# A change to a kernel

A Trainium2 kernel in raw Bass. Each change is traced through the code before it is run; then its result is given, and at the end why.

## The inputs

From the reference program:

~~~python
D_MODEL = 1024
BATCH = 1
SEQ = 512
DEPTH = 1
DEC_BATCH = 8
DEC_SEQ = 1
PAST_LEN = 4096
PAGE_SIZE = 128
SB_HEADS = 8
SB_HEAD_DIM = 64
SB_WIDTH = SB_HEADS * SB_HEAD_DIM
SB_BLOCK = 128
SB_BIAS_HI = -2.0
SB_BIAS_LO = -10.0
GLA_HEADS = 4
GLA_DK = 64
GLA_DV = 128
GLA_KW = GLA_HEADS * GLA_DK
GLA_VW = GLA_HEADS * GLA_DV
GLA_GATE_RANK = 16
GLA_GATE_TAU = 16.0
GLA_CHUNK = 64
PEER_HEADS = 8
PEER_N_KEYS = 128
PEER_N_EXPERTS = PEER_N_KEYS * PEER_N_KEYS
PEER_TOPK = 16
PEER_QDIM = 256
PEER_HALF = PEER_QDIM // 2
PEER_BLOCK = 256
PLE_DIM = 256
RMS_EPS = 1e-6
_IN_SIZES = (SB_WIDTH, SB_WIDTH, SB_WIDTH,
             GLA_KW, GLA_KW, GLA_VW, GLA_VW,
             GLA_GATE_RANK,
             D_MODEL, D_MODEL)
IN_COLS = sum(_IN_SIZES)
_IN_SPLITS = tuple(int(s) for s in np.cumsum(_IN_SIZES)[:-1])
kernel_name = 'hybrid_stickbreak_gla_peer_step'
~~~

The reference program's inputs, by name, type and shape:

~~~text
x_prompt: float32 [1, 512, 1024]
x_sample: float32 [8, 1, 1024]
p_prompt: float32 [1, 1, 512, 256]
p_sample: float32 [1, 8, 1, 256]
cache_k: float32 [1, 320, 128, 8, 64]
cache_v: float32 [1, 320, 128, 8, 64]
state_gla: float32 [1, 8, 4, 64, 128]
page_table: int32 [8, 32]
norm1_g: float32 [1, 1024]
w_in: float32 [1, 1024, 5136]
b_gate: float32 [1, 2, 1024]
qa_norm_g: float32 [1, 64]
ka_norm_g: float32 [1, 64]
sb_bias: float32 [1, 8]
w_alpha: float32 [1, 16, 256]
b_alpha: float32 [1, 256]
ob_norm_g: float32 [1, 128]
w_up_a: float32 [1, 512, 1024]
w_up_b: float32 [1, 512, 1024]
w_o: float32 [1, 1024, 1024]
norm2_g: float32 [1, 1024]
w_peer_q: float32 [1, 1024, 2048]
peer_sub_keys: float32 [1, 8, 2, 128, 128]
expert_u: float32 [1, 16384, 1024]
expert_v: float32 [1, 16384, 1024]
norm3_g: float32 [1, 1024]
w_ple: float32 [1, 256, 1024]
w_ple_gate: float32 [1, 1024, 1024]
~~~

## The kernel

This version passes the check below. Parts that the changes do not touch are left out, as marked.

~~~python
from contextlib import ExitStack
import numpy as np
import concourse.bass as bass
from concourse import mybir
F32 = mybir.dt.float32
U32 = mybir.dt.uint32
I32 = mybir.dt.int32
ALU = mybir.AluOpType
ACT = mybir.ActivationFunctionType
AX = mybir.AxisListType
P = 128
D = 1024
KD = D // P
SEQ = 512
NB = 8
T = SEQ + NB
HALF = T // 2
HALVES = ((0, HALF), (HALF, T))
NT = SEQ // P
ROWS = [P] * NT + [NB]
H = 8
HD = 64
GH = 4
GDK, GDV = 64, 128
CHUNK = 64
NCH = SEQ // CHUNK
RANK = 16
TAU = 16.0
PAGES = 32
PAGE_ROW = H * HD
PAGE_COLS = 32
PH = 8
NKEYS = 128
TOPK = 16
SEL = PH * TOPK
PLE = 256
EPS = 1e-6
NEG = -1e30
LOWEST = -3.0e38
Y_BANKS = ((2, 3), (0, 1))
RING_K = 8
PRODS = 4
RING_V = 8
KEYS_BANK = (6, 7, 0, 1)
V_EARLY = 4
V_BANK = (4, 5, 7, 6, 6, 7, 6, 7)
FOLD_AT = {0: 4, 3: 5, 6: 6}
STD_BUF = (0, 1, 0, 1, 2, 3, 4, 0)
RING_W = 4
RING_G = 8
SEGMENTS = 8
SEG = SEL // RING_G // SEGMENTS
S_QA, S_KA, S_QB, S_KB, S_VA, S_VB, S_RB, S_GA, S_GB = 0, 4, 8, 10, 12, 16, 20, 24, 32
S_UP, S_WO, S_PQ, S_END = 40, 48, 56, 72
CONSTS = {}
def _consts():
    i, j = np.arange(P)[:, None], np.arange(P)[None, :]
    pieces = [
        ("ident", i == j),
        ("mean_model", np.full((P, P), 1.0 / D)),
        ("mean_head", (i // HD == j // HD) / float(HD)),
        ("mean_gdv", np.full((P, P), 1.0 / GDV)),
        ("neg_tri", -1.0 * (i >= j)),
        ("neg_ones", np.full((P, P), -1.0)),
        ("neg_mask", NEG * (i >= j)),
        ("keep_mask", i < j),
        ("gla_mask", (i <= j) & (i // CHUNK == j // CHUNK)),
        ("chunk_reset", np.broadcast_to(np.arange(SEQ) % CHUNK != 0, (P, SEQ))),
# ... lines 69 to 76 left out
    at = 0
# ... lines 78 to 81 left out
N_CONST = _consts().shape[1]
V_G1, V_QG, V_KG, V_BA, V_BG, V_OG, N_VEC = 0, 8, 9, 10, 12, 28, 29
class Steps:
    def __init__(self, eng, own):
        self.eng, self.own, self.count, self.last = eng, own, {}, None
    def also(self, op, *args, signal=None, **kw):
        sem = signal if signal is not None else self.own
        key = sem.name
        self.count[key] = self.count.get(key, 0) + 1
        op(*args, **kw).then_inc(sem, 1)
        self.last = (sem, self.count[key])
    def settle(self):
        if self.last is not None:
            self.eng.wait_ge(*self.last)
    def then(self, op, *args, signal=None, **kw):
        self.settle()
        self.also(op, *args, signal=signal, **kw)
def lay(start, sizes):
    out = {}
    for name, n in sizes:
        out[name] = (start, start + n)
        start += n
    return out, start
def build(nc, A):
    with ExitStack() as ctx:
        COLS = 53200
        arena = ctx.enter_context(nc.sbuf_tensor("arena", [P, COLS], F32))
        bank = [ctx.enter_context(nc.psum_tensor(f"bank{i}", [P, 512], F32))[:, :] for i in range(8)]
        def sem(name):
            return ctx.enter_context(nc.semaphore(name))
        def sems(name, n):
            return [sem(f"{name}{i}") for i in range(n)]
        kept, at = lay(0, [("consts", N_CONST), ("vecs", 32), ("wring", RING_W * 1024)])
# ... lines 115 to 142 left out
        def view(name):
            a, b = maps[name]
            return arena[:, a:b]
        def cst(name):
            a, b = CONSTS[name]
            return arena[:, maps["consts"][0] + a:maps["consts"][0] + b]
        vecs = view("vecs")
        ident = cst("ident")
# ... lines 151 to 153 left out
        vab = view("vab").rearrange("p (t c) -> p t c", t=5)
        h1 = vab
        srb = view("srb").rearrange("p (m t) -> p m t", m=4)
        qk = view("qk").rearrange("p (m t) -> p m t", m=8)
# ... lines 158 to 162 left out
        bias_row = view("rowh")
# ... lines 164 to 168 left out
        tmp = view("tmp")
# ... lines 170 to 178 left out
        yaT = arena[:, a0:a0 + 4 * T].rearrange("p (m t) -> p m t", m=4)
# ... lines 180 to 225 left out
        def end_buffers(t):
            return (fin_samples, x3_samples, (0, 1), (2, 3)) if t == NT else (fin, xn3T, (4, 5), (6, 7))
# ... lines 228 to 230 left out
        scratch_s = nc.dram_tensor("scratch_scores", (NB, 16 * NKEYS), F32, kind="Internal").ap()
        scratch_v = nc.dram_tensor("scratch_best", (NB, 16 * TOPK), F32, kind="Internal").ap()
        scratch_i = nc.dram_tensor("scratch_places", (NB, 16 * TOPK), U32, kind="Internal").ap()
        scratch_e = nc.dram_tensor("scratch_expert", (NB, SEL), U32, kind="Internal").ap()
        scratch_g = nc.dram_tensor("scratch_gate", (NB, SEL), F32, kind="Internal").ap()
        scratch_x = nc.dram_tensor("scratch_x", (NB, D), F32, kind="Internal").ap()
        items = []
        ends = {}
        def tile_items(s, kind, j):
            for half in range(2):
                items.append((kind, j, half))
            ends[s] = len(items)
        for j in range(8):
            tile_items(S_QA + j, "qk", j)
        AB_ITEM = len(items)
# ... lines 246 to 248 left out
        ALPHA_ITEM = len(items)
# ... lines 250 to 253 left out
        RB_ITEM = len(items)
        for j in range(4):
            tile_items(S_RB + j, "rb", j)
        GATE_ITEM = len(items)
        for j in range(16):
            tile_items(S_GA + j, "gate", j)
        N_ITEMS = len(items)
# ... lines 261 to 281 left out
        z_ready, att_l, att_r, att_sp, acc_ready, att_w, y_ready, y_taken = (
            sem(n) for n in ("z_ready", "att_l", "att_r", "att_sp", "acc_ready", "att_w", "y_ready", "y_taken"))
        v_masked, v_done, v_taken = sem("v_masked"), sem("v_done"), sem("v_taken")
# ... lines 285 to 299 left out
        def w_free(s):
            if s < S_UP:
                if s in ends:
                    return proj_ready, ends[s]
                base = {S_VA: 0, S_VB: 3}[S_VA if s < S_VB else S_VB]
                return kstep, base + (s - (S_VA if s < S_VB else S_VB)) + 1
            if s < S_WO:
                return up_ready, 4 * (s - S_UP + 1)
            if s < S_PQ:
                n = s - S_WO
                return (wo_ready, 5 * (n // 4 + 1)) if n % 4 == 3 else (kstep, 6 + 3 * (n // 4) + n % 4 + 1)
            return pq_ready, 2 * (s - S_PQ + 1)
        block = ctx.enter_context(nc.Block())
        @block.sync
        def _(sp):
# ... lines 315 to 319 left out
            sp.dma_start(alw, A["w_alpha"]).then_inc(wab_landed, 16)
            sp.dma_start(bias_row, A["sb_bias"].partition_broadcast(P)).then_inc(wab_landed, 16)
            def stream(a, b):
                for s in range(a, b):
                    if s >= RING_W:
                        sp.wait_ge(*w_free(s - RING_W))
                    sp.dma_start(wring[:, s % RING_W], A["w_stream"][s]).then_inc(w_in_slot[s % RING_W], 16)
            stream(0, S_RB + RING_W)
            sp.wait_ge(qk_done, 8)
            sp.dma_start(A["new_kT"].rearrange("(m p) t -> p m t", p=P), qk[:, 4:8]).then_inc(out_done, 16)
            sp.wait_ge(proj_taken, ALPHA_ITEM + 4 + 5)
            sp.dma_start(A["new_v"][0:SEQ].rearrange("(t p) c -> p t c", p=P), vab[:, 0:NT, 0:512]).then_inc(out_done, 16)
            sp.dma_start(A["new_v"][SEQ:T], vab[0:NB, NT, 0:512]).then_inc(out_done, 16)
            stream(S_RB + RING_W, S_UP)
            sp.wait_ge(table_landed, 16)
# ... lines 335 to 350 left out
            sp.dma_start(A["gla_sample"], sstate).then_inc(out_done, 16)
            sp.wait_ge(y_ready, 4)
            sp.wait_ge(out_done, 16 * 5)
            sp.wait_ge(v_done, NB)
# ... lines 355 to 389 left out
            for t in range(NT + 1):
                sp.wait_ge(y_out, t + 1)
                R = ROWS[t]
# ... lines 393 to 395 left out
        def _(pool):
# ... lines 397 to 399 left out
            def load_page(ring, cache, landed, page, s):
                pool.dma_start(ring[:, s, :], cache[bass.ds(page, 1)].rearrange("a p n -> (a p) n")).then_inc(landed[s], 16)
# ... lines 402 to 413 left out
            for t in range(NT):
                pool.wait_ge(sel_ready, t + 1)
                with pool.Fori(0, SEL // RING_G) as i:
                    for g in range(4):
                        pool.wait_ge(g_used, i * 4 + (t * 64 + g + 1))
                        pair = slot_idx[:, 2 * g:2 * g + 2]
                        rows = expert[:, t, bass.ds(i * 8 + 2 * g, 2)]
                        pool.tensor_tensor(pair, rows, zero_u, ALU.add).then_inc(idx_copied, 1)
                        pool.wait_ge(idx_copied, i * 4 + (t * 64 + g + 1))
                        pool.tensor_tensor(idx_guard, pair, zero_u, ALU.add)
# ... lines 424 to 432 left out
        def _(act):
            c = Steps(act, act_steps)
            A_ = nc.scalar.activation
# ... lines 436 to 443 left out
            def take(i):
# ... lines 445 to 456 left out
                elif kind in ("va", "vb"):
                    o = 0 if kind == "va" else 512
                    R = ROWS[j]
# ... lines 460 to 464 left out
            def squares(j):
                if j >= 2:
                    act.wait_ge(qkmean, 2 * (j - 1))
                for half, (a, b) in enumerate(HALVES):
                    if half == 0:
                        c.settle()
                    c.also(A_, qk_sq[:, j % 2, a:b], qk[:, j, a:b], ACT.Square, signal=qksq)
            def roots(j):
                if j in (2, 3, 7):
                    act.wait_ge(qk_done, {2: 1, 3: 2, 7: 3}[j])
                for half, (a, b) in enumerate(HALVES):
                    act.wait_ge(qkmean, 2 * j + half + 1)
                    c.also(A_, qk_std[:, STD_BUF[j], a:b], bank[6 + half][:, 0:HALF], ACT.Sqrt, bias=cst("eps"), signal=qkstd)
# ... lines 478 to 491 left out
            def sample_logs(q):
                act.wait_ge(zb_ready, q + 1)
                c.then(A_, part_l, part_l, ACT.Exp, scale=-1.0)
                c.then(A_, part_l, part_l, ACT.Ln, bias=1.0, signal=dec_l)
            def sample_weights(q):
                act.wait_ge(dec_arg, q + 1)
                c.also(A_, zs[:, 512 * q:512 * q + 512], zs[:, 512 * q:512 * q + 512], ACT.Exp, signal=dec_w)
# ... lines 499 to 511 left out
            def take_v(b):
                act.wait_ge(v_done, b + 1)
                c.also(A_, v_cols[:, :, b], bank[V_BANK[b]][:, 0:4], ACT.Copy, signal=v_taken)
# ... lines 515 to 529 left out
            for u in range(2):
                for par in range(2):
                    act.wait_ge(o_ready, 2 * u + par + 1)
                    src = bank[2 + par].rearrange("p (tt m c) -> p m tt c", tt=2, m=2)
                    dst = ob[:, :, 256 * u:256 * u + 256].rearrange("p (m par) (tt c) -> p par m tt c", par=2, tt=2)[:, par]
                    c.also(A_, dst, src, ACT.Copy, signal=o_taken)
            take_v(3)
            for par in range(2):
                act.wait_ge(so_ready, par + 1)
                src = bank[7 if par == 0 else 1][:, 0:16].rearrange("p (m b) -> p m b", m=2)
                dst = ob[:, :, SEQ:T].rearrange("p (m par) b -> p par m b", par=2)[:, par]
                c.also(A_, dst, src, ACT.Copy, signal=o_taken)
            act.wait_ge(ss_ready, 1)
            for h in range(GH):
                c.settle()
                if h >= 2:
                    act.wait_ge(ob_mean, 2 * (h - 1))
                c.also(A_, ob_tmp[:, h % 2], ob[:, h], ACT.Square, signal=ob_sq)
                if h >= 1:
                    act.wait_ge(yb_ready, h)
                for half, (a, b) in enumerate(HALVES):
                    act.wait_ge(ob_mean, 2 * h + half + 1)
                    c.also(A_, ob_tmp[:, 2, a:b], bank[4 + half][:, 0:HALF], ACT.Sqrt, bias=cst("eps"), signal=ob_std)
            act.wait_ge(yb_ready, GH)
            for h in range(H):
                if h in FOLD_AT:
                    take_v(FOLD_AT[h])
                bias_h = bias_row[:, h:h + 1]
                if h >= 1:
                    act.wait_ge(att_sp, h)
                at = 0
                for n in range(NT):
                    w = SEQ - P * n
                    act.wait_ge(z_ready, NT * h + n + 1)
                    c.also(A_, tmp[:, at:at + w], bank[n][:, 0:w], ACT.Identity, bias=bias_h, signal=att_l)
                    at += w
                act.wait_ge(att_r, h + 1)
                c.then(A_, tmp[:, 1280:2560], tmp[:, 1280:2560], ACT.Exp, scale=-1.0)
                c.then(A_, tmp[:, 1280:2560], tmp[:, 1280:2560], ACT.Ln, bias=1.0, signal=att_l)
                at = 0
                for n in range(NT):
                    w = SEQ - P * n
                    act.wait_ge(acc_ready, NT * h + n + 1)
                    c.also(A_, tmp[:, 3840 + at:3840 + at + w], bank[n][:, 0:w], ACT.Exp, bias=bias_h, signal=att_w)
                    at += w
                if h % 2 == 1:
                    act.wait_ge(y_ready, h // 2 + 1)
                    c.also(A_, yaT[:, h // 2, 0:SEQ], bank[4 + h // 2 % 2][:, :], ACT.Copy, signal=y_taken)
            take_v(NB - 1)
            c.settle()
            c.also(A_, yaT[:, :, SEQ:T], v_cols, ACT.Copy, signal=y_taken)
            act.wait_ge(second_landed, 32)
            for t in range(5):
                R = ROWS[t]
                act.wait_ge(wo_taken, 5 + t + 1)
                c.settle()
                c.also(A_, view("onehot")[0:R, 0:D], h1[0:R, t], ACT.Square, accum_out=ssq[0:R, t:t + 1])
                c.then(A_, ssq[0:R, 5 + t:6 + t], ssq[0:R, t:t + 1], ACT.Sqrt, bias=cst("eps")[0:R], scale=1.0 / D, signal=h_std)
            for t in range(5):
                for k2 in range(2 if t < NT else 1):
                    n = 2 * t + k2
                    act.wait_ge(x2t_ready, n + 1)
                    if t < NT:
                        c.also(A_, xn2T[:, 4 * k2:4 * k2 + 4, t * P:t * P + P],
                               bank[2 + n % 6].rearrange("p (k c) -> p k c", k=4), ACT.Copy, signal=x2t_taken)
                    else:
                        c.also(A_, xn2T[:, :, SEQ:T], bank[2 + n % 6][:, 0:64].rearrange("p (k c) -> p k c", k=8),
                               ACT.Copy, signal=x2t_taken)
            def take_scores(j):
                act.wait_ge(s_ready, 2 * j + 1)
                c.also(A_, s_all[:, 0:NT, j, :], bank[4 + j % 2].rearrange("p (t n) -> p t n", t=NT), ACT.Copy, signal=s_taken)
                act.wait_ge(s_ready, 2 * j + 2)
                c.also(A_, s_all[0:NB, NT, j, :], bank[6 + j % 2][0:NB, 0:P], ACT.Copy, signal=s_taken)
# ... lines 603 to 611 left out
            def softmax_exp(t):
                act.wait_ge(soft_in, t + 1)
                c.also(A_, top[0:ROWS[t], 1], top[0:ROWS[t], 1], ACT.Exp, signal=soft_e)
            def h2_root(t):
                R = ROWS[t]
                act.wait_ge(h2_ready, t + 1)
                if 1 <= t < NT:
                    act.wait_ge(y_out, t)
                c.also(A_, end_buffers(t)[0][0:R], h1[0:R, t], ACT.Square, accum_out=ssq[0:R, t:t + 1])
                c.then(A_, ssq[0:R, 5 + t:6 + t], ssq[0:R, t:t + 1], ACT.Sqrt, bias=cst("eps")[0:R], scale=1.0 / D, signal=h3_std)
            def x3_columns(t):
                R = ROWS[t]
                _, columns, banks, _ = end_buffers(t)
                for c2 in range(2):
                    act.wait_ge(x3t_ready, 2 * t + c2 + 1)
                    c.also(A_, columns[:, 4 * c2:4 * c2 + 4, 0:R],
                           bank[banks[c2]][:, 0:4 * R].rearrange("p (k c) -> p k c", k=4), ACT.Copy, signal=x3t_taken)
            def ple_sigmoid(t):
                R = ROWS[t]
                rows, _, _, banks = end_buffers(t)
                c.settle()
                for c2 in range(2):
                    act.wait_ge(ple_ready, 4 * t + c2 + 1)
                    c.also(A_, rows[0:R, 512 * c2:512 * c2 + 512], bank[banks[c2]][0:R, :], ACT.Sigmoid, signal=ple_sig)
            softmax_exp(0)
            for t in range(NT):
                for k in range(SEGMENTS):
# ... lines 639 to 646 left out
                    with act.Fori(k * SEG, (k + 1) * SEG) as i:
                        for g in range(4):
# ... lines 649 to 653 left out
                            A_(diag[:, 2 * g], ident, ACT.Copy, scale=coef[:, 2 * g:2 * g + 1])
                            A_(diag[:, 2 * g + 1], ident, ACT.Copy, scale=coef[:, 2 * g + 1:2 * g + 2]).then_inc(diag_ready, 1)
            h2_root(NT - 1)
            x3_columns(NT - 1)
# ... lines 658 to 668 left out
        def _(dve):
            c = Steps(dve, dve_steps)
            V = nc.vector
            def absolute(out, x):
                return V.scalar_tensor_tensor(out=out, in0=x, scalar=-1.0, in1=x, op0=ALU.mult, op1=ALU.max)
            dve.wait_ge(consts_landed, 32)
# ... lines 675 to 683 left out
            def head_norm(j):
                gain = V_QG if j < 4 else V_KG
                dve.wait_ge(qkstd, 2 * (j + 1))
                std = qk_std[:, STD_BUF[j]]
                c.then(V.reciprocal, std, std)
                c.then(V.scalar_tensor_tensor, out=qk[:, j], in0=qk[:, j], scalar=vecs[:, gain:gain + 1], in1=std,
                       op0=ALU.mult, op1=ALU.mult, signal=qk_done)
# ... lines 691 to 695 left out
            def sum_heads(b, g, s):
                V.tensor_reduce(z4[:, bass.ds(b, 1), bass.ds(g, 1), :].rearrange("p a c h -> p (a c h)"),
                                prod[:, s % PRODS].rearrange("p (h d) -> p h d", h=H), AX.X, ALU.add).then_inc(k_free, 1)
            def k_pages(samples, rounds):
                begin = samples[0] == 0 and rounds[0] == 0
                with dve.Fori(*samples) as b:
                    with dve.Fori(*rounds) as g:
                        for s in range(RING_K):
# ... lines 704 to 708 left out
                            V.tensor_tensor(prod[:, s % PRODS], kring[:, s], qbc[:, bass.ds(b, 1), :].rearrange("p a n -> p (a n)"),
                                            ALU.mult).then_inc(k_mul, 1)
                            if s:
                                sum_heads(b, g * -RING_K + (PAGES - s), s - 1)
                        dve.wait_ge(k_mul, b * PAGES + g * RING_K + RING_K)
                        sum_heads(b, g * -RING_K + (PAGES - RING_K), RING_K - 1)
            def two_samples(q):
                return zs[:, 512 * q:512 * q + 512]
            def scores_bias(q):
                dve.wait_ge(k_free, RING_K + 2 * (q + 1) * PAGES)
                zb3 = two_samples(q).rearrange("p (b h g) -> p b h g", b=2, h=H)
                brow = bias_row.rearrange("p (b h g) -> p b h g", b=1, g=1).to_broadcast([P, 2, H, PAGES])
                c.also(V.tensor_tensor, zb3, zb3, brow, ALU.add)
                c.then(absolute, part_l, two_samples(q), signal=zb_ready)
            def scores_softplus(q):
                dve.wait_ge(dec_l, q + 1)
                if q >= 1:
                    dve.wait_ge(dec_z, q)
                c.also(V.scalar_tensor_tensor, out=part_sp, in0=two_samples(q), scalar=0.0, in1=part_l, op0=ALU.max, op1=ALU.add)
                c.then(V.tensor_tensor_scan, part_sum, cst("page_reset"), part_sp, 0.0, ALU.mult, ALU.add, signal=dec_sp)
            def scores_argument(q):
                dve.wait_ge(dec_z, q + 1)
                c.also(V.tensor_tensor, two_samples(q), two_samples(q), bank[KEYS_BANK[q]][:, :], ALU.add, signal=dec_arg)
# ... lines 732 to 757 left out
            def own_heads(b):
                dve.wait_ge(v_free, RING_V + (b + 1) * PAGES)
                if b >= 2:
                    dve.wait_ge(v_done, b - 1)
                own = cst("own_head").rearrange("p (h o) -> p h o", o=1).to_broadcast([P, H, HD])
                by_head = lambda x: x.rearrange("p (h d) -> p h d", d=HD)
                c.also(V.tensor_tensor, by_head(v_own[b % 2]), by_head(bank[V_BANK[b]][:, :]), own, ALU.mult, signal=v_masked)
# ... lines 765 to 787 left out
            for u in range(2):
# ... lines 789 to 792 left out
                for ch4 in range(4):
                    cc = 4 * u + ch4
                    c.settle()
                    for m in range(2):
                        ub = (4 if u == 0 else 0) + cc % 2
                        ucol = (ch4 // 2 * 2 + m) * P
                        c.also(V.scalar_tensor_tensor, out=states[:, cc + 1, m], in0=states[:, cc, m],
                               scalar=chunk_decay[:, m * NCH + cc:m * NCH + cc + 1], in1=bank[ub][:, ucol:ucol + P],
                               op0=ALU.mult, op1=ALU.add, signal=states_done if (cc in (3, 7) and m == 1) else None)
            own_heads(3)
            dve.wait_ge(state_landed, 16)
            for b in range(NB):
                dve.wait_ge(vb_ready, b + 1)
                for par in range(2):
                    rows = slice(64 * par, 64 * par + 64)
                    v_b = bank[7].rearrange("p (m q e) -> p q m e", m=2, q=2)[rows, par]
                    k_b = qkb[rows, 2:4, SEQ + b:SEQ + b + 1].to_broadcast([64, 2, GDV])
                    c.also(V.tensor_tensor, kv[rows, b], v_b, k_b, ALU.mult, signal=vb_taken if par else None)
            dec = sample_decay.rearrange("p m (b o) -> p b m o", o=1).to_broadcast([P, NB, 2, GDV])
            c.then(V.tensor_tensor, sstate, sstate, dec, ALU.mult)
            c.then(V.tensor_tensor, sstate, sstate, kv, ALU.add, signal=ss_ready)
            for h in range(GH):
                dve.wait_ge(ob_std, 2 * (h + 1))
                c.then(V.reciprocal, ob_tmp[:, 2], ob_tmp[:, 2])
                c.also(V.scalar_tensor_tensor, out=srb[:, h], in0=ob[:, h], scalar=vecs[:, V_OG:V_OG + 1], in1=srb[:, h],
                       op0=ALU.mult, op1=ALU.mult)
                c.then(V.tensor_tensor, srb[:, h], srb[:, h], ob_tmp[:, 2], ALU.mult, signal=yb_ready)
            own_heads(4)
            for h in range(H):
                dve.wait_ge(att_l, 5 * h + 4)
                if h >= 1:
                    dve.wait_ge(acc_ready, NT * h)
                c.also(absolute, tmp[:, 1280:2560], tmp[:, 0:1280], signal=att_r)
                dve.wait_ge(att_l, 5 * h + 5)
                c.also(V.scalar_tensor_tensor, out=tmp[:, 2560:3840], in0=tmp[:, 0:1280], scalar=0.0, in1=tmp[:, 1280:2560],
                       op0=ALU.max, op1=ALU.add)
                at = 2560
                c.settle()
                for n in range(NT):
                    c.also(V.tensor_tensor, tmp[:, at:at + P], tmp[:, at:at + P], cst("keep_mask"), ALU.mult,
                           signal=att_sp if n == NT - 1 else None)
                    at += SEQ - P * n
                if h + 1 in FOLD_AT:
                    own_heads(FOLD_AT[h + 1])
            own_heads(NB - 1)
            for m in range(8):
                for q in range(4):
                    i = 4 * m + q
                    a, b = HALVES[q % 2]
                    dve.wait_ge(up_ready, i + 1)
                    gm = gates[:, (m if q < 2 else 8 + m), a:b]
                    c.also(V.tensor_tensor, gm, gm, bank[i % 8][:, 0:HALF], ALU.mult, signal=up_taken)
                c.then(V.tensor_tensor, gates[:, m], gates[:, m], gates[:, 8 + m], ALU.add, signal=mix_ready)
            dve.wait_ge(rows_landed, 32)
            for i in range(10):
                t, half = i % 5, i // 5
                R = ROWS[t]
                dve.wait_ge(wo_ready, i + 1)
                hh = h1[0:R, t, 512 * half:512 * half + 512]
                c.also(V.tensor_tensor, hh, hh, bank[i % 8][0:R, :], ALU.add, signal=wo_taken)
            dve.wait_ge(second_landed, 32)
            for t in range(5):
                R = ROWS[t]
                dve.wait_ge(h_std, t + 1)
                c.also(V.reciprocal, rstd2[0:R, t:t + 1], ssq[0:R, 5 + t:6 + t])
                c.then(V.scalar_tensor_tensor, out=xn2[0:R, t], in0=h1[0:R, t], scalar=rstd2[0:R, t:t + 1], in1=g2[0:R],
                       op0=ALU.mult, op1=ALU.mult, signal=xn2_ready)
            def two_best(values, best, where, done=None):
                for part in range(2):
                    pick = slice(8 * part, 8 * part + 8)
# ... lines 863 to 872 left out
            FIRST_HALF, LAST_HALF, ALL = slice(0, PH // 2), slice(PH // 2, PH), slice(0, PH)
            def select_lists(t, heads):
                R = ROWS[t]
                s4 = v16[0:R, t].rearrange("p (h c) k -> p h c k", c=2)[:, heads]
                c4 = cand[0:R, heads].rearrange("p h (i j) -> p h i j", i=TOPK)
                wide = [R, heads.stop - heads.start, TOPK, TOPK]
                s1 = s4[:, :, 0].rearrange("p h (k o) -> p h k o", o=1).to_broadcast(wide)
                s2 = s4[:, :, 1].rearrange("p h (o k) -> p h o k", o=1).to_broadcast(wide)
                c.then(V.tensor_tensor, c4, s1, s2, ALU.add)
            def select_best(t, heads):
                R = ROWS[t]
# ... lines 884 to 895 left out
            def select_keys(t, part, heads):
                R = ROWS[t]
                wide = [R, heads.stop - heads.start, TOPK, TOPK]
                hot = onehot[0:R, heads]
                iota = cst("iota16")[0:R].rearrange("p (a b j) -> p a b j", a=1, b=1).to_broadcast(wide)
                c.settle()
                place = top[0:R, 5 + part, heads].rearrange("p h (k o) -> p h k o", o=1).to_broadcast(wide)
                keys = i16f[0:R].rearrange("p (h c) (o k) -> p h c o k", c=2, o=1)[:, heads, part].to_broadcast(wide)
                c.also(V.tensor_tensor, hot, place, iota, ALU.is_equal)
                c.then(V.tensor_tensor, hot, hot, keys, ALU.mult)
                c.then(V.tensor_reduce, top[0:R, 7 + part, heads], hot, AX.X, ALU.add)
            def select_end(t):
                R = ROWS[t]
                c.settle()
                flat = lambda x: x.rearrange("p h k -> p (h k)")
                c.also(V.scalar_tensor_tensor, out=expert[0:R, t], in0=flat(top[0:R, 7]), scalar=float(NKEYS), in1=flat(top[0:R, 8]),
                       op0=ALU.mult, op1=ALU.add)
                dve.wait_ge(soft_e, t + 1)
                c.also(V.tensor_reduce, den[0:R], top[0:R, 1], AX.X, ALU.add)
                c.then(V.reciprocal, den[0:R], den[0:R])
                c.then(V.tensor_tensor, gate[0:R, t].rearrange("p (h k) -> p h k", h=PH), top[0:R, 1],
                       den[0:R].rearrange("p (h o) -> p h o", o=1).to_broadcast([R, PH, TOPK]), ALU.mult, signal=sel_ready)
# ... lines 918 to 927 left out
            def residual(t):
                R = ROWS[t]
                dve.wait_ge(y_sum, t + 1)
                c.settle()
                for c2 in range(2):
                    hh = h1[0:R, t, 512 * c2:512 * c2 + 512]
                    c.also(V.tensor_tensor, hh, hh, bank[Y_BANKS[t % 2][c2]][0:R, :], ALU.add, signal=h2_ready if c2 else None)
            def third_norm(t):
                R = ROWS[t]
                dve.wait_ge(h3_std, t + 1)
                c.also(V.reciprocal, rstd2[0:R, 5:6], ssq[0:R, 5 + t:6 + t])
                c.then(V.scalar_tensor_tensor, out=xn2[0:R, t], in0=h1[0:R, t], scalar=rstd2[0:R, 5:6], in1=g3[0:R],
                       op0=ALU.mult, op1=ALU.mult, signal=xn3_ready)
            def embed(t):
                R = ROWS[t]
                rows, _, banks, _ = end_buffers(t)
                dve.wait_ge(ple_sig, 2 * (t + 1))
                for c2 in range(2):
                    dve.wait_ge(ple_ready, 4 * t + 3 + c2)
                    ff = rows[0:R, 512 * c2:512 * c2 + 512]
                    c.also(V.tensor_tensor, ff, ff, bank[banks[c2]][0:R, :], ALU.mult)
                c.then(V.tensor_tensor, h1[0:R, t], h1[0:R, t], rows[0:R], ALU.add, signal=y_out)
# ... lines 950 to 952 left out
            for t in range(NT):
                for k in range(SEGMENTS):
# ... lines 955 to 977 left out
                    with dve.Fori(k * SEG, (k + 1) * SEG) as i:
                        for g in range(4):
# ... lines 980 to 985 left out
                            V.tensor_tensor(coef[:, 2 * g:2 * g + 2], act_g[:, 2 * g:2 * g + 2], gate[:, t, bass.ds(i * 8 + 2 * g, 2)],
                                            ALU.mult).then_inc(gated, 1)
            residual(NT - 1)
            third_norm(NT - 1)
# ... lines 990 to 1001 left out
        def _(pe):
# ... lines 1003 to 1010 left out
            def weights(s):
                pe.wait_ge(w_in_slot[s % RING_W], 16 * (s // RING_W + 1))
                return wring[:, s % RING_W]
            def item(i):
                if i >= 6:
                    pe.wait_ge(proj_taken, i - 5)
                return bank[i % 6]
            made_items = [0]
            def project(s):
                w = weights(s).rearrange("p (k c) -> p k c", k=KD)
                for a, b in HALVES:
                    out = item(made_items[0])[:, 0:HALF]
                    made_items[0] += 1
                    for k in range(KD):
                        if s == 0 and a == 0:
                            pe.wait_ge(xn_ready, k + 1)
                        last = mm(out, w[:, k], xn[:, k, a:b], start=(k == 0), stop=(k == KD - 1))
                    last.then_inc(proj_ready, 1)
            def head_means(j):
                pe.wait_ge(qksq, 2 * (j + 1))
                if j >= 1:
                    pe.wait_ge(qkstd, 2 * j)
                for half, (a, b) in enumerate(HALVES):
                    mm(bank[6 + half][:, 0:HALF], cst("mean_head"), qk_sq[:, j % 2, a:b], start=True, stop=True).then_inc(qkmean, 1)
            for j in range(8):
                project(S_QA + j)
# ... lines 1037 to 1060 left out
            for m in range(2):
                for a, b in HALVES:
                    mm(item(made_items[0])[:, 0:HALF], alw[:, m * P:m * P + P], abT[0:RANK, a:b], start=True, stop=True).then_inc(proj_ready, 1)
                    made_items[0] += 1
            for s0 in (S_VA, S_VB):
# ... lines 1066 to 1077 left out
            def later_keys(q):
                pe.wait_ge(dec_sp, q + 1)
                late = lambda x: x.rearrange("p (r g) -> p r g", g=PAGES)
                out = bank[KEYS_BANK[q]][:, :]
                mm(out, cst("neg_tri"), part_sp, start=True, stop=True)
                mm(late(out)[:, :, 1:PAGES], cst("neg_ones"), late(part_sum)[:, :, 0:PAGES - 1],
                   start=False, stop=True, skip_group_check=True).then_inc(dec_z, 1)
            for j in range(4):
                project(S_RB + j)
            for j in range(16):
                if j == 1:
                    later_keys(0)
                elif j == 11:
                    later_keys(1)
                project(S_GA + j)
            w4 = zs.rearrange("p (b h g) -> p b g h", b=NB, h=H)
            zrow = cst("zeros")[:, 0:1].to_broadcast([P, 512])
            rounds = PAGES // RING_V
            def v_rounds(b, first, end):
                out = bank[V_BANK[b]]
                if first == 0:
                    if b >= 4:
                        pe.wait_ge(v_taken, max(b - 1, 4))
                    mm(out[:, :], cst("zeros")[:, 0:1].to_broadcast([P, P]), zrow, start=True, stop=True)
                for g in range(first, end):
                    for s in range(RING_V):
                        if b < V_EARLY:
                            pe.wait_ge(v_early[s], 16 * (b * rounds + g + 1))
                        else:
                            pe.wait_ge(v_landed[s], 16 * ((b - V_EARLY) * rounds + g + 1))
                        at = PAGE_COLS * (s % (P // PAGE_COLS))
                        mm(out[at:at + H, :], w4[:, b, PAGES - 1 - g * RING_V - s], vring[:, s],
                           start=False, stop=True, skip_group_check=True).then_inc(v_free, 1)
            def v_fold(b):
                pe.wait_ge(v_masked, b + 1)
                for m in range(4):
                    last = mm(bank[V_BANK[b]][:, m:m + 1], v_own[b % 2][:, m * P:m * P + P], cst("one"), start=True, stop=True)
                last.then_inc(v_done, 1)
            pe.wait_ge(proj_taken, N_ITEMS)
# ... lines 1117 to 1132 left out
            v_rounds(3, 0, 1)
            pe.wait_ge(v_taken, 3)
            pe.wait_ge(gla_in, 3)
            qrow = lambda par: slice(64 * par, 64 * par + 64)
# ... lines 1137 to 1174 left out
            for b in range(NB):
                if b >= 1:
                    pe.wait_ge(vb_taken, b)
                mm(bank[7][:, :], ident[0:NB, b:b + 1].to_broadcast([NB, P]), vab[0:NB, NT, 512:1024], start=True, stop=True).then_inc(vb_ready, 1)
            v_fold(3)
            pe.wait_ge(dec_w, 4)
            v_rounds(4, 0, 1)
            pe.wait_ge(ss_ready, 1)
            for par in range(2):
                for m in range(2):
                    for b in range(NB):
                        last = mm(bank[7 if par == 0 else 1][:, m * NB + b:m * NB + b + 1], sstate[qrow(par), b, m],
                                  qkb[qrow(par), m, SEQ + b:SEQ + b + 1], start=True, stop=True)
                last.then_inc(so_ready, 1)
            for h in range(GH):
                pe.wait_ge(ob_sq, h + 1)
                if h >= 1:
                    pe.wait_ge(ob_std, 2 * h)
                for half, (a, b) in enumerate(HALVES):
                    mm(bank[4 + half][:, 0:HALF], cst("mean_gdv"), ob_tmp[:, h % 2, a:b], start=True, stop=True).then_inc(ob_mean, 1)
                if h < GH - 1:
                    v_rounds(4, h + 1, h + 2)
            def v_round(r):
                v_rounds(5 + r // rounds, r % rounds, r % rounds + 1)
            pe.wait_ge(yb_ready, GH)
            for h in range(H):
                m, rows = h // 2, qrow(h % 2)
                if h >= 1:
                    pe.wait_ge(att_w, NT * h)
                if h in FOLD_AT:
                    v_fold(FOLD_AT[h])
                for n in range(NT):
                    mm(bank[n][:, 0:SEQ - P * n], qk[rows, 4 + m, n * P:n * P + P], qk[rows, m, n * P:SEQ],
                       start=True, stop=True).then_inc(z_ready, 1)
                v_round(h + h // 2)
                pe.wait_ge(att_sp, h + 1)
                at = [2560, 3072, 3456, 3712]
                for n in range(NT):
                    w = SEQ - P * n
                    mm(bank[n][:, 0:w], cst("neg_tri"), tmp[:, at[n]:at[n] + w], start=False, stop=True, skip_group_check=True)
                    for k2 in range(n + 1, NT):
                        mm(bank[n][:, P * (k2 - n):w], cst("neg_ones"), tmp[:, at[k2]:at[k2] + SEQ - P * k2],
                           start=False, stop=True, skip_group_check=True)
                    mm(bank[n][:, 0:P], ident, cst("neg_mask"), start=False, stop=True, skip_group_check=True).then_inc(acc_ready, 1)
                if h % 2 == 1:
                    v_round(h + h // 2 + 1)
                if m >= 2:
                    pe.wait_ge(y_taken, m - 1)
                for n in range(NT):
                    pe.wait_ge(att_w, NT * h + n + 1)
                    last = mm(bank[4 + m % 2][rows, P * n:SEQ], vab[:, n, h * HD:h * HD + HD], tmp[:, at[n] + 1280:at[n] + 1280 + SEQ - P * n],
                              start=(n == 0), stop=(n == NT - 1), skip_group_check=True)
                if h % 2 == 1:
                    last.then_inc(y_ready, 1)
            v_fold(NB - 1)
            pe.wait_ge(y_taken, 5)
            for m in range(8):
                w = weights(S_UP + m).rearrange("p (u k c) -> p u k c", u=2, k=4)
                for q in range(4):
                    i = 4 * m + q
                    a, b = HALVES[q % 2]
                    if i >= 8:
                        pe.wait_ge(up_taken, i - 7)
                    src = yaT if q < 2 else srb
                    for k in range(4):
                        last = mm(bank[i % 8][:, 0:HALF], w[:, q // 2, k], src[:, k, a:b], start=(k == 0), stop=(k == 3))
# ... lines 1241 to 1257 left out
            for t in range(5):
                R = ROWS[t]
# ... lines 1260 to 1268 left out
            def scores(j):
                pe.wait_ge(pq_taken, 2 * (j + 1))
                if j >= 2:
                    pe.wait_ge(s_taken, 2 * (j - 1))
                for t in range(NT):
                    last = mm(bank[4 + j % 2][:, t * P:t * P + P], qp[:, j % 2, t * P:t * P + P], sk[:, j], start=True, stop=True)
                last.then_inc(s_ready, 1)
                mm(bank[6 + j % 2][0:NB, 0:P], qp[:, j % 2, SEQ:T], sk[:, j], start=True, stop=True).then_inc(s_ready, 1)
            pe.wait_ge(x2t_taken, 9)
            for j in range(16):
# ... lines 1279 to 1291 left out
            def x3_columns(t):
                R = ROWS[t]
                banks = end_buffers(t)[2]
                pe.wait_ge(xn3_ready, t + 1)
                if 1 <= t < NT:
                    pe.wait_ge(y_out, t)
                for k in range(KD):
                    last = tr(bank[banks[k // 4]][:, (k % 4) * R:(k % 4) * R + R], xn2[0:R, t, k * P:k * P + P], ident[0:R, 0:R])
                    if k % 4 == 3:
                        last.then_inc(x3t_ready, 1)
            def ple_gate(t, c2):
                R = ROWS[t]
                _, columns, _, banks = end_buffers(t)
                pe.wait_ge(x3t_taken, 2 * (t + 1))
                for k in range(KD):
                    last = mm(bank[banks[c2]][0:R, :], columns[:, k, 0:R], wpg[:, k, 512 * c2:512 * c2 + 512], start=(k == 0), stop=(k == KD - 1))
                last.then_inc(ple_ready, 1)
            def ple_embedding(t):
                R = ROWS[t]
                banks = end_buffers(t)[2]
                for c2 in range(2):
                    for k in range(2):
                        last = mm(bank[banks[c2]][0:R, :], pT[:, k, t * P:t * P + R], ple_w[:, k, 512 * c2:512 * c2 + 512], start=(k == 0), stop=(k == 1))
                    last.then_inc(ple_ready, 1)
# ... lines 1316 to 1345 left out
            for r in range(8):
                for c2 in range(2):
                    last = mm(bank[yb[c2]][0:NB, :], diag[:, r, 0:NB], gring[:, r, D + 512 * c2:D + 512 * c2 + 512],
                              start=(r == 0), stop=(r == 7), skip_group_check=True)
            mm(bank[yb[1]][0:NB, :], ident[:, 0:NB], zrow, start=False, stop=True, skip_group_check=True).then_inc(y_sum, 1)
            ple_gate(NT - 1, 1)
            x3_columns(NT)
# ... lines 1353 to 1356 left out
def kernel(x_prompt, x_sample, p_prompt, p_sample, cache_k, cache_v, state_gla, page_table, norm1_g, w_in, b_gate,
# ... lines 1358 to 1362 left out
    def tiles(w):
        k, m = w.shape[0] // P, w.shape[1] // P
        return w.reshape(k, P, m, P).transpose(2, 1, 0, 3).reshape(m, P, k * P)
    def by_pairs(w):
        j = w.shape[1] // 512
        return w.reshape(4, 2, P, j, 512).transpose(3, 0, 2, 1, 4).reshape(4 * j, P, 1024)
    def by_feature(a):
        return a.reshape(a.shape[0], -1, P).transpose(2, 1, 0)
    wi = n(w_in)[0]
    cut = np.cumsum([512, 512, 512, 256, 256, 512, 512, 16, 1024, 1024])
# ... lines 1373 to 1377 left out
    col = lambda a: a.reshape(-1, P).T
    vecs = np.concatenate([
        col(n(norm1_g)[0]), np.tile(n(qa_norm_g)[0], 2)[:, None], np.tile(n(ka_norm_g)[0], 2)[:, None],
# ... lines 1381 to 1407 left out
    for name, a in feeds.items():
        arrays[name + "_in"] = np.ascontiguousarray(a)
        aps[name] = nc.dram_tensor(name + "_in", a.shape, mybir.dt.from_np(a.dtype), kind="ExternalInput").ap()
    for name, shape in outs.items():
        aps[name] = nc.dram_tensor(name + "_out", shape, F32, kind="ExternalOutput").ap()
# ... lines 1413 to 1422 left out
~~~

## The check

Each version is built for the chip and then run in the instruction-level simulator with its race detector on. The run must end, and the outputs must be finite and agree with the reference within bounds. A version can fail by a data race, a semaphore race, a deadlock, NaN or inf, wrong values, a read of memory that it has not written, or a refusal by the build. The simulator fills memory that was never written with NaN and refuses most reads of bytes that still belong to an earlier tile. The race detector takes semaphore waits and drains, with what follows from them, as order. Queue order serves between TensorE's matmuls and transposes, except in the row-tile case below; on another engine it does not order a compute instruction's write after an earlier compute instruction's read, whatever the distance. It also counts as data races, when nothing orders them, two engines on one PSUM bank and 32-partition quadrant, reads included; two matmuls from different row tiles of one tiling mode into one bank and quadrant; and two Pool instructions in which different Q7 cores both read or both write the same 16 partitions, the cores being counted from each operand's start partition. A wait on an engine's compute instruction covers its earlier compute instructions. Most reads of SBUF or PSUM bytes last written under another tensor's name are refused, padding included.

## Change 1, to the kernel above

~~~diff
--- before.py
+++ after.py
@@ -43,7 +43,13 @@
 RING_V = 8
 KEYS_BANK = (6, 7, 0, 1)
 V_EARLY = 4
-V_BANK = (4, 5, 7, 6, 6, 7, 6, 7)
+V_BANK = (4, 5, 7, 6, 0, 0, 0, 0)
+Z_BANKS = ((2, 3, 4), (5, 6, 7))
+Y_BANK = 1
+Z_PARTS = (((0, 0),), ((1, 0), (3, 384)), ((2, 0),))
+Z_AT = {0: 0, 1: 512, 3: 896, 2: 1024}
+Z_COLS = 1280
+V_AT = ((0,), (1, 2), (3,), (4,), (5, 6), (7,), (8, 9), (10, 11))
 FOLD_AT = {0: 4, 3: 5, 6: 6}
 STD_BUF = (0, 1, 0, 1, 2, 3, 4, 0)
 RING_W = 4
@@ -551,30 +557,40 @@
                     act.wait_ge(ob_mean, 2 * h + half + 1)
                     c.also(A_, ob_tmp[:, 2, a:b], bank[4 + half][:, 0:HALF], ACT.Sqrt, bias=cst("eps"), signal=ob_std)
             act.wait_ge(yb_ready, GH)
+            def head_area(h):
+                at = 2 * Z_COLS * (h % 2)
+                return tmp[:, at:at + Z_COLS], tmp[:, at + Z_COLS:at + 2 * Z_COLS]
+            def head_logits(h):
+                logits, _ = head_area(h)
+                for n in range(3):
+                    w = 512 if n < 2 else 256
+                    act.wait_ge(z_ready, 3 * h + n + 1)
+                    c.also(A_, logits[:, 512 * n:512 * n + w], bank[Z_BANKS[h % 2][n]][:, 0:w], ACT.Identity, bias=bias_row[:, h:h + 1], signal=att_l)
+            def head_logs(h):
+                _, soft = head_area(h)
+                act.wait_ge(att_r, h + 1)
+                c.then(A_, soft, soft, ACT.Exp, scale=-1.0)
+                c.then(A_, soft, soft, ACT.Ln, bias=1.0, signal=att_l)
+            def head_weights(h):
+                logits, _ = head_area(h)
+                for n in range(3):
+                    w = 512 if n < 2 else 256
+                    act.wait_ge(acc_ready, 3 * h + n + 1)
+                    c.also(A_, logits[:, 512 * n:512 * n + w], bank[Z_BANKS[h % 2][n]][:, 0:w], ACT.Exp, bias=bias_row[:, h:h + 1], signal=att_w)
+            for h in range(2):
+                head_logits(h)
+                head_logs(h)
             for h in range(H):
                 if h in FOLD_AT:
                     take_v(FOLD_AT[h])
-                bias_h = bias_row[:, h:h + 1]
-                if h >= 1:
-                    act.wait_ge(att_sp, h)
-                at = 0
-                for n in range(NT):
-                    w = SEQ - P * n
-                    act.wait_ge(z_ready, NT * h + n + 1)
-                    c.also(A_, tmp[:, at:at + w], bank[n][:, 0:w], ACT.Identity, bias=bias_h, signal=att_l)
-                    at += w
-                act.wait_ge(att_r, h + 1)
-                c.then(A_, tmp[:, 1280:2560], tmp[:, 1280:2560], ACT.Exp, scale=-1.0)
-                c.then(A_, tmp[:, 1280:2560], tmp[:, 1280:2560], ACT.Ln, bias=1.0, signal=att_l)
-                at = 0
-                for n in range(NT):
-                    w = SEQ - P * n
-                    act.wait_ge(acc_ready, NT * h + n + 1)
-                    c.also(A_, tmp[:, 3840 + at:3840 + at + w], bank[n][:, 0:w], ACT.Exp, bias=bias_h, signal=att_w)
-                    at += w
+                head_weights(h)
+                if h + 2 < H:
+                    head_logits(h + 2)
                 if h % 2 == 1:
                     act.wait_ge(y_ready, h // 2 + 1)
-                    c.also(A_, yaT[:, h // 2, 0:SEQ], bank[4 + h // 2 % 2][:, :], ACT.Copy, signal=y_taken)
+                    c.also(A_, yaT[:, h // 2, 0:SEQ], bank[Y_BANK][:, :], ACT.Copy, signal=y_taken)
+                if h + 2 < H:
+                    head_logs(h + 2)
             take_v(NB - 1)
             c.settle()
             c.also(A_, yaT[:, :, SEQ:T], v_cols, ACT.Copy, signal=y_taken)
@@ -819,19 +835,18 @@
                 c.then(V.tensor_tensor, srb[:, h], srb[:, h], ob_tmp[:, 2], ALU.mult, signal=yb_ready)
             own_heads(4)
             for h in range(H):
-                dve.wait_ge(att_l, 5 * h + 4)
-                if h >= 1:
-                    dve.wait_ge(acc_ready, NT * h)
-                c.also(absolute, tmp[:, 1280:2560], tmp[:, 0:1280], signal=att_r)
-                dve.wait_ge(att_l, 5 * h + 5)
-                c.also(V.scalar_tensor_tensor, out=tmp[:, 2560:3840], in0=tmp[:, 0:1280], scalar=0.0, in1=tmp[:, 1280:2560],
-                       op0=ALU.max, op1=ALU.add)
-                at = 2560
+                at = 2 * Z_COLS * (h % 2)
+                logits, soft = tmp[:, at:at + Z_COLS], tmp[:, at + Z_COLS:at + 2 * Z_COLS]
+                dve.wait_ge(att_l, 4 * h + 3)
+                c.also(absolute, soft, logits, signal=att_r)
+                dve.wait_ge(att_l, 4 * h + 4)
+                c.also(V.scalar_tensor_tensor, out=soft, in0=logits, scalar=0.0, in1=soft, op0=ALU.max, op1=ALU.add)
                 c.settle()
-                for n in range(NT):
-                    c.also(V.tensor_tensor, tmp[:, at:at + P], tmp[:, at:at + P], cst("keep_mask"), ALU.mult,
-                           signal=att_sp if n == NT - 1 else None)
-                    at += SEQ - P * n
+                far = soft[:, 0:1024].rearrange("p (a c) -> p a c", a=2)[:, :, 0:P]
+                near = soft[:, 896:1152].rearrange("p (a c) -> p a c", a=2)
+                keep = cst("keep_mask").rearrange("p (a c) -> p a c", a=1).to_broadcast([P, 2, P])
+                c.also(V.tensor_tensor, far, far, keep, ALU.mult)
+                c.also(V.tensor_tensor, near, near, keep, ALU.mult, signal=att_sp)
                 if h + 1 in FOLD_AT:
                     own_heads(FOLD_AT[h + 1])
             own_heads(NB - 1)
@@ -1097,7 +1112,7 @@
                 out = bank[V_BANK[b]]
                 if first == 0:
                     if b >= 4:
-                        pe.wait_ge(v_taken, max(b - 1, 4))
+                        pe.wait_ge(v_taken, b)
                     mm(out[:, :], cst("zeros")[:, 0:1].to_broadcast([P, P]), zrow, start=True, stop=True)
                 for g in range(first, end):
                     for s in range(RING_V):
@@ -1197,35 +1212,50 @@
             def v_round(r):
                 v_rounds(5 + r // rounds, r % rounds, r % rounds + 1)
             pe.wait_ge(yb_ready, GH)
+            def head_scores(h):
+                m, rows = h // 2, qrow(h % 2)
+                for j, parts in enumerate(Z_PARTS):
+                    for n, col in parts:
+                        last = mm(bank[Z_BANKS[h % 2][j]][:, col:col + SEQ - P * n], qk[rows, 4 + m, n * P:n * P + P], qk[rows, m, n * P:SEQ],
+                                  start=(col == 0), stop=True, skip_group_check=True)
+                    last.then_inc(z_ready, 1)
+            def head_sums(h):
+                at = 2 * Z_COLS * (h % 2) + Z_COLS
+                soft = tmp[:, at:at + Z_COLS]
+                pe.wait_ge(att_sp, h + 1)
+                for j, parts in enumerate(Z_PARTS):
+                    out = bank[Z_BANKS[h % 2][j]]
+                    for n, col in parts:
+                        w = SEQ - P * n
+                        mm(out[:, col:col + w], cst("neg_tri"), soft[:, Z_AT[n]:Z_AT[n] + w], start=False, stop=True, skip_group_check=True)
+                        for k2 in range(n + 1, NT):
+                            mm(out[:, col + P * (k2 - n):col + w], cst("neg_ones"), soft[:, Z_AT[k2]:Z_AT[k2] + SEQ - P * k2],
+                               start=False, stop=True, skip_group_check=True)
+                        last = mm(out[:, col:col + P], ident, cst("neg_mask"), start=False, stop=True, skip_group_check=True)
+                    last.then_inc(acc_ready, 1)
+            def head_values(h):
+                m, rows = h // 2, qrow(h % 2)
+                at = 2 * Z_COLS * (h % 2)
+                if m >= 1:
+                    pe.wait_ge(y_taken, m)
+                for j, parts in enumerate(Z_PARTS):
+                    pe.wait_ge(att_w, 3 * h + j + 1)
+                    for n, _ in parts:
+                        last = mm(bank[Y_BANK][rows, P * n:SEQ], vab[:, n, h * HD:h * HD + HD], tmp[:, at + Z_AT[n]:at + Z_AT[n] + SEQ - P * n],
+                                  start=(n == 0), stop=(n == 2), skip_group_check=True)
+                if h % 2 == 1:
+                    last.then_inc(y_ready, 1)
+            head_scores(0)
+            head_scores(1)
             for h in range(H):
-                m, rows = h // 2, qrow(h % 2)
-                if h >= 1:
-                    pe.wait_ge(att_w, NT * h)
                 if h in FOLD_AT:
                     v_fold(FOLD_AT[h])
-                for n in range(NT):
-                    mm(bank[n][:, 0:SEQ - P * n], qk[rows, 4 + m, n * P:n * P + P], qk[rows, m, n * P:SEQ],
-                       start=True, stop=True).then_inc(z_ready, 1)
-                v_round(h + h // 2)
-                pe.wait_ge(att_sp, h + 1)
-                at = [2560, 3072, 3456, 3712]
-                for n in range(NT):
-                    w = SEQ - P * n
-                    mm(bank[n][:, 0:w], cst("neg_tri"), tmp[:, at[n]:at[n] + w], start=False, stop=True, skip_group_check=True)
-                    for k2 in range(n + 1, NT):
-                        mm(bank[n][:, P * (k2 - n):w], cst("neg_ones"), tmp[:, at[k2]:at[k2] + SEQ - P * k2],
-                           start=False, stop=True, skip_group_check=True)
-                    mm(bank[n][:, 0:P], ident, cst("neg_mask"), start=False, stop=True, skip_group_check=True).then_inc(acc_ready, 1)
-                if h % 2 == 1:
-                    v_round(h + h // 2 + 1)
-                if m >= 2:
-                    pe.wait_ge(y_taken, m - 1)
-                for n in range(NT):
-                    pe.wait_ge(att_w, NT * h + n + 1)
-                    last = mm(bank[4 + m % 2][rows, P * n:SEQ], vab[:, n, h * HD:h * HD + HD], tmp[:, at[n] + 1280:at[n] + 1280 + SEQ - P * n],
-                              start=(n == 0), stop=(n == NT - 1), skip_group_check=True)
-                if h % 2 == 1:
-                    last.then_inc(y_ready, 1)
+                head_sums(h)
+                for r in V_AT[h]:
+                    v_round(r)
+                head_values(h)
+                if h + 2 < H:
+                    head_scores(h + 2)
             v_fold(NB - 1)
             pe.wait_ge(y_taken, 5)
             for m in range(8):
~~~

### Trace

1. Hunks, in order.
 - Constants: `V_BANK` for b = 4..7 becomes 0. New are `Z_BANKS`, `Y_BANK = 1`, `Z_PARTS`, `Z_AT`, `Z_COLS` and `V_AT`.
 - ACT: `head_logits`, `head_logs` and `head_weights` work in two areas of `tmp`, two heads ahead; `att_l`, `att_w` and `y_taken` are touched.
 - DVE: in-place softplus, two paired masks, `att_l` thresholds 4h+3 and 4h+4; the `acc_ready` wait is gone.
 - PE `v_rounds`: `v_taken` wait becomes b.
 - PE heads: `head_scores`, `head_sums`, `head_values`; banks 2-4 (even h), 5-7 (odd h), 1 (y), 0 (v); three `z_ready`, `acc_ready` and `att_w` per head.

2. Layout. Widths are 512, 384, 256, 128. Bank j=0 holds n=0. Bank j=1 holds n=1 at columns 0..383 and n=3 at 384..511. Bank j=2 holds n=2 at 0..255. ACT copies bank j to `512 * n`, so n=1 lands at 512, n=3 at 512+384 = 896, n=2 at 1024. `Z_AT` says the same. Areas are 0..2559 and 2560..5119; the old code wrote up to 3840+1280 = 5120, so `tmp` suffices.

3. Accumulate bits. Does n=3, with `start=(col == 0)` false, add onto stale data? The n=1 matmul has M=128 and start set, and by the Trainium skill's PSUM page its zero region is the whole bank over all four quadrants. It sets bits only on columns 0..383, so n=3 overwrites. In `head_sums` all bits are set and adds follow: for n=1, k2=3, the output is columns 256..384 and `soft[896:1024]`, 128 wide on both sides. For n=0, k2=2 it is 256..512 with `soft[1024:1280]`. Widths agree.

4. Y accumulation. The order of n is 0, 1, 3, 2; n=0 starts and covers all 512 columns of its 64 rows, later ones add, and `stop` falls on n=2, issued last. Even h clears only quadrants 0-1 and odd h only 2-3, so one bank carries the pair. Head 2's start waits for `y_taken` 1, which is ACT's copy in trip 1.

5. Masks. `far` picks 0:128 and 512:640, the diagonals of n=0 and n=1. `near` is 896:1024 and 1024:1152, the diagonals of n=3 and n=2. `c.settle()` stands between the softplus and the masks. The two masks are disjoint, and `near` signals `att_sp`, whose wait covers `far`. Operands are SBUF on all partitions, so no quadrant mismatch arises.

6. `att_l` counting. ACT emits logits(0) 1-3, Ln(0) 4, logits(1) 5-7, Ln(1) 8, then in trip 0 logits(2) 9-11 and Ln(2) 12. DVE h=2 waits 11 and 12. For h=7: 31 and 32, produced in trip 5. One engine makes all increments.

7. Write-after-read in `tmp`.
 - ACT logits(2) overwrites the weights of head 0, which PE reads in `head_values(0)`. ACT waits `z_ready` 7..9, and `head_scores(2)` is issued after `head_values(0)`; the Trainium skill's TensorE page has matmuls complete in program order.
 - DVE `absolute` for h=2 overwrites `soft` read by `head_sums(0)`; it waits `att_l` 11, which follows the same `z_ready`.
 - ACT `head_weights(h)` writes over logits that DVE reads; the chain softplus, `att_sp`, `head_sums`, `acc_ready` closes it, and also orders ACT's own earlier write there.
 - In-place softplus: `absolute` to `att_r` to Exp, then Ln through `c.then`, then `att_l`, then DVE. Each hop waits.
 The dropped `att_sp` and `acc_ready` waits are thus replaced by the two areas and these chains.

8. PSUM conflicts among heads. `head_sums(h)` writes banks ACT read in `head_logits(h)`: `att_sp` follows `att_l`. ACT weights read bank j after `acc_ready` 3h+j+1, while PE is in bank j+1 or elsewhere. `head_scores(h+2)` rewrites the trio only after `head_values(h)` waited `att_w` 3h+3. Row tiles: even heads use rows 0..63 on banks 2-4, odd heads rows 64..127 on 5-7, so the adjacent `head_scores(0)` and `head_scores(1)` never share a bank. Could `z_ready` 1 be met by head 1's increment? Matmuls finish in program order across row groups on the same page, so no.

9. First entry to the new banks. All PE head work follows `yb_ready` 4. ACT's readers of banks 2, 3 (o copies), 6 (`take_v(3)`), 7 and 1 (so copies), 4 and 5 (Sqrt) come before `ob_std`, which precedes `yb_ready`. DVE's `kv` reads of bank 7 are earlier on DVE. Closed for 1..7.

10. Bank 0 for b=4 is taken earlier, at `v_rounds(4, 0, 1)`, during the GLA phase. Who reads bank 0 then? The state update with u=1 uses `ub` = 0 and 1 on DVE, but it precedes `own_heads(3)`, and `v_fold(3)` just before waited `v_masked` 4. `KEYS_BANK[2]` is bank 0, read by `scores_argument(2)`; `dec_w` 4 is waited. ACT readers before `take_v(3)` are covered by `v_taken` 4. Lines 1137 to 1174 are left out, but any DVE or ACT reader lying before those points is covered too. The so matmuls use 7 and 1, the means 4 and 5, so nothing collides during rounds 1..3.

11. Bank 0 reuse for b=5..7. b=5 starts with r=0 in trip 0 and waits `v_taken` 5, that is `take_v(4)`. b=6 starts with r=4 in trip 3, waiting 6; b=7 with r=8 in trip 6, waiting 7. The folds are at trips 0, 3, 6 on PE, before these rounds, and ACT takes at the same trips. `V_AT` gives r 0..3 by trip 2, 4..7 by trip 5, 8..11 by trip 7, so `own_heads(5)`, `(6)`, `(7)` find their counts. The bank has one sample live at a time.

12. Deadlock question. ACT reaches `take_v(4)` after logs(0) and logs(1); these need DVE heads 0 and 1, which need `z_ready` 6, issued by PE before `v_fold(4)`. `own_heads(4)` precedes DVE's loop and needs v pages of b=4.
 The tight middle case: DVE runs `own_heads(5)` after h=2, waiting r=3 in PE trip 2. ACT trip 1 sits in `head_logs(3)`, waiting for DVE h=3. PE trip 2 needs `att_sp` 3 (done before `own_heads(5)`) and, for r=3, no `v_taken`; trip 1's `head_values(1)` needed `head_weights(1)`, ahead of `head_logs(3)`. So r=3 goes, DVE goes on, ACT goes on.
 Same shape at h=5: `own_heads(6)` needs r=7 in PE trip 5, after `att_sp` 6 and `head_values(4)`, whose weights ACT makes in trip 4 before `head_logs(6)`. It frees itself too.
 Trip 3: r=4 needs `take_v(5)`, after `head_logs(4)` on ACT, which needs DVE h=4 and `z_ready` 15 from the end of PE trip 2. Available.
 ACT's `y_ready` wait in trip 1 comes after logits(3), needing `head_scores(3)`, which has no wait after `head_values(1)`.

13. Tail. `y_taken` counts 4 plus the sample copy, 5, matching PE's wait. The up matmuls over banks 0..7 come after it; ACT's last reads of all banks precede that increment, and `v_masked` 8 covers DVE. SP's `y_ready` 4 still follows every head. Hidden waits on `z_ready`, `acc_ready`, `att_w` or `att_l`, whose totals fell to 24, 24, 24 and 32, cannot be excluded in left-out lines; the printed ones are all updated.

14. Weighing. No fault was found. The riskiest access is bank 0 written by `v_rounds(4, 0, 1)` in the GLA phase, closed by `v_fold(3)`'s `pe.wait_ge(v_masked, b + 1)` with `pe.wait_ge(dec_w, 4)`; next is the `tmp` reuse, closed by `head_scores(h + 2)` standing after `head_values(h)`. The forecast is a pass.

Verdict before the run: it passes the check (chance of passing: 85 in 100).

### Result

The version passed the check. It also gave the right result on a Trainium2 chip.

## Why change 1 passed

A near version deadlocked:

~~~text
DeadlockException: Deadlock detected!
simulate(): machine quiescent with 48 timeline(s) still parked — deadlock:
  core 0 I-12124: parked on SemWait { wait: SyncWait { sync_type: semaphore, id: 153, ant_name: Some("v_free"), wait_mode: sem_ge_reg, wait_value: None, wait_reg: Some("Pool_tmp_781") }, receive_overhead_ns: 8 }
  core 0 I-1698: parked on SemWait { wait: SyncWait { sync_type: semaphore, id: 181, ant_name: Some("z_ready"), wait_mode: sem_ge_imm, wait_value: Some(22), wait_reg: None }, receive_overhead_ns: 8 }
[cut]
~~~

From that version to this one:

~~~diff
--- before.py
+++ after.py
@@ -50,4 +50,5 @@
 Z_AT = {0: 0, 1: 512, 3: 896, 2: 1024}
 Z_COLS = 1280
+V_AT = ((0,), (1, 2), (3,), (4,), (5, 6), (7,), (8, 9), (10, 11))
 FOLD_AT = {0: 4, 3: 5, 6: 6}
 STD_BUF = (0, 1, 0, 1, 2, 3, 4, 0)
@@ -1251,7 +1252,6 @@
                     v_fold(FOLD_AT[h])
                 head_sums(h)
-                v_round(h + h // 2)
-                if h % 2 == 1:
-                    v_round(h + h // 2 + 1)
+                for r in V_AT[h]:
+                    v_round(r)
                 head_values(h)
                 if h + 2 < H:
~~~

It holds because each sample's rounds now begin no earlier than the head that folds the sample before it. Samples 4 to 7 share bank 0, so `pe.wait_ge(v_taken, b)` makes sample b's first round wait for `take_v(b - 1)`. That copy needs `v_fold(b - 1)`, which PE itself issues before the heads for b = 4 and at heads 0, 3 and 6 for b = 5, 6 and 7. `V_AT` starts samples 5, 6 and 7 with rounds 0, 4 and 8 in heads 0, 3 and 6, after those folds.

The near version's formula put rounds 7 and 8 in head 5. Round 8 opens sample 7 and needs `v_taken` 7, but `v_fold(6)` stands in head 6, later in PE's own order. PE would wait on an event only it can cause.

The message fits. `z_ready` 22 is 3·7+1, likely `head_logits(7)` on ACT, which needs the `head_scores(7)` that ends PE's head 5. The `v_free` wait is likely Pool wanting ring slots that PE no longer frees. PE's own parked wait is cut.

In the kernel before the change the same placement was safe: samples 5, 6, 7 used banks 7, 6, 7 and the wait was `max(b - 1, 4)`, so round 8 needed only `take_v(5)`. The deciding rule is queue order against semaphore counts, from the code.

The trace in hindsight. The forecast was right. Step 11 decided it: "b=7 with r=8 in trip 6, waiting 7", with the folds placed before those rounds. Step 12 walks trips 2, 3 and 5 for deadlock but omits trip 6. There `take_v(6)` follows `head_logs(7)`, whose scores (`z_ready` 24) end PE trip 5, so it closes. Step 14 ranks the bank 0 write in the GLA phase as riskiest; the near version broke at the round placement instead. Step 10 touches left-out lines and step 13 leaves open unseen waits on the reduced totals; the simulator pass settles both for the check, and the chip result was right.

To carry over. When accumulators that alternated between banks are folded into one bank with a stricter release wait, check for each sample that its first round stands after the fold of the previous sample in the issuing engine's own program order.
